# A change to a kernel

A Trainium2 kernel in raw Bass for eight cores. Each change is traced through the code before it is run; then its result is given, and at the end why.

## The inputs

From the reference program:

~~~python
D_MODEL = 1024
BATCH = 4
SEQ = 4096
DEPTH = 4
DEC_BATCH = 8
DEC_SEQ = 32
PAST_LEN = 2048
CHUNK = 64
N_MIXERS = 4
EXPAND = 2
D_INNER = EXPAND * D_MODEL
MLP_BLOCK = 128
MLP_GROUPS = 8
MLP_GROUP_W = D_INNER // MLP_GROUPS
SCONV_W = 3
CCONV_W = 31
POOL_WINDOWS = (2, 4, 8, 16)
POOL_GROUPS = len(POOL_WINDOWS)
POOL_GROUP_W = D_INNER // POOL_GROUPS
POOL_HIST = max(POOL_WINDOWS) - 1
EPS = 1e-6
kernel_name = "hybrid_streaming_encoder_step"
def setup_inputs(seed: int = 0) -> dict:
    key = jax.random.key(seed)
    ks = jax.random.split(key, 32)
    f32 = jnp.float32
    D, E = D_MODEL, D_INNER
    def nrm(k, shape, scale=1.0):
        return jax.random.normal(k, shape, f32) * scale
    return {
        "x_prompt": nrm(ks[0], (BATCH, SEQ, D)),
        "x_sample": nrm(ks[1], (DEC_BATCH, DEC_SEQ, D)),
        "state_conv_b": nrm(ks[2], (DEC_BATCH, SCONV_W - 1, E)),
        "state_conv_c": nrm(ks[3], (DEC_BATCH, CCONV_W - 1, E), 0.5),
        "state_pool_d": nrm(ks[4], (DEC_BATCH, POOL_HIST, E)),
        "c_prompt": nrm(ks[5], (BATCH, D)),
        "c_sample": nrm(ks[6], (DEC_BATCH, D)),
        "w_ada": nrm(ks[7], (DEPTH, D, 3 * D), 0.5 * D ** -0.5),
        "b_ada": nrm(ks[8], (DEPTH, 3 * D), 0.02),
        "g_norm": 1.0 + nrm(ks[9], (DEPTH, D), 0.02),
        "w_in_a": nrm(ks[10], (D, 3 * E), D ** -0.5),
        "ln_a_g": 1.0 + nrm(ks[11], (E,), 0.02),
        "ln_a_b": nrm(ks[12], (E,), 0.02),
        "w_s_a": nrm(ks[13], (MLP_GROUPS, MLP_BLOCK, MLP_BLOCK), MLP_BLOCK ** -0.5),
        "b_s_a": 1.0 + nrm(ks[14], (MLP_GROUPS, MLP_BLOCK), 0.02),
        "w_out_a": nrm(ks[15], (E, D), E ** -0.5),
        "w_in_b": nrm(ks[16], (D, 4 * E), D ** -0.5),
        "w_conv_b": nrm(ks[17], (SCONV_W, E), SCONV_W ** -0.5),
        "w_out_b": nrm(ks[18], (E, D), E ** -0.5),
        "w_in_c": nrm(ks[19], (D, 3 * E), D ** -0.5),
        "w_conv_c": nrm(ks[20], (CCONV_W, E), CCONV_W ** -0.5),
        "b_conv_c": nrm(ks[21], (E,), 0.02),
        "ln_c_g": 1.0 + nrm(ks[22], (E,), 0.02),
        "ln_c_b": nrm(ks[23], (E,), 0.02),
        "w_out_c": nrm(ks[24], (E, D), E ** -0.5),
        "w_in_d": nrm(ks[25], (D, 2 * E), D ** -0.5),
        "w_pool_d": nrm(ks[26], (POOL_GROUPS, POOL_GROUP_W, POOL_GROUP_W), POOL_GROUP_W ** -0.5),
        "scale_pool_d": 1.0 + nrm(ks[27], (E,), 0.1),
        "w_out_d": nrm(ks[28], (E, D), E ** -0.5),
        "g_final": 1.0 + nrm(ks[29], (D,), 0.02),
    }
~~~

## The kernel

This version passes the check below. Parts that the changes do not touch are left out, as marked.

~~~python
import numpy as np
import concourse.bass as bass
import concourse.mybir as mybir
from concourse.bass_utils import run_bass_kernel_spmd
F32 = mybir.dt.float32
BF16 = mybir.dt.bfloat16
ALU = mybir.AluOpType
AF = mybir.ActivationFunctionType
AX = mybir.AxisListType.X
XY = mybir.AxisListType.XY
D = 1024
E = 2048
EPS = 1e-6
HALO = 50
# ... lines 15 to 29 stand in the diff
CST = [("c", 16), ("gn", 32), ("bada", 96), ("gf", 8), ("maskc", 1), ("invc", 64), ("prm", 128), ("st", 16 * 47)]
CST_OFF = {}
_o = 0
for _n, _w in CST:
    CST_OFF[_n] = (_o, _w)
    _o += _w
CST_W = _o
CST_HEAD = 16 + 32 + 96
def span(g, late):
    o = LATE if g == 0 and late else 0
    return HOFF[g] + o, NCOL[g] - o
def v3(v, a):
    return v.rearrange("p (a b) -> p a b", a=a)
def eorder(l):
    return [e for e in range(16) if e not in LAST[l]] + list(LAST[l])
class Signal:
    def __init__(self, nc, name, known):
        self.sem = nc.alloc_semaphore(name)
        self.n = 0
        self.at = {}
        self.known = known.get(name, {})
    def tick(self, *key, by=1):
        self.n += by
        self.at[key] = self.n
        return by
    def __getitem__(self, key):
        return self.known.get(key if isinstance(key, tuple) else (key,), 1)
class Pair:
    def __init__(self, known):
        self.turn = 0
        self.slot = {}
        self.out = {}
        self.held = {}
        self.known = known
    def take(self, key):
        self.turn ^= 1
        self.slot[key] = self.turn
        before = self.held.get(self.turn)
        self.held[self.turn] = key
        return self.turn, before
    def of(self, key):
        return self.known["slot"].get(key, 0)
    def emptied(self, key, signals):
# ... lines 73 to 76 left out
        self.sem = [nc.alloc_semaphore("ring_%d" % i) for i in range(NSLOT)]
# ... lines 78 to 88 left out
        free, place, count, after, k = list(range(NSLOT)), {}, [0] * NSLOT, {}, 0
# ... lines 90 to 112 left out
def build_program(known):
# ... lines 114 to 147 left out
    ps = Pair(known["psum"])
# ... lines 149 to 204 left out
    PS = nc.alloc_psum_tensor("ps", [128, 4096], F32)[:, :]
# ... lines 206 to 210 left out
    def ring_ap(spec):
        i = ring.slot(spec)
        return ringT[:, i * 2048:(i + 1) * 2048]
    def whole(g, sl, late=False):
        return PSB[:, 3 * sl:3 * sl + 3, 0:span(g, late)[1] // 3]
    def pieces(g, sl, late=False):
        W = span(g, late)[1] // 3
        if g == 0:
            return [(PSB[:, 3 * sl:3 * sl + 3, 0:W], 0, span(0, late)[1], 3, 0)]
        t = NPA - 2 * W
        return [(PSB[:, 3 * sl:3 * sl + 2, 0:W], 0, 2 * W, 2, 0),
                (PSB[:, 3 * sl + 2, 0:t], 2 * W, t, 1, 0),
                (PSB[:, 3 * sl + 2, t:t + 32], NPA, 32, 1, 1)]
    def shp(ap, nb):
        return v3(ap, nb) if nb > 1 else ap
    def norm_of(l, g):
        gn, ln = (1, l) if g == 0 else (0, l + 1)
        return gn, ln, 1 if l == 2 else 0
    def norm_span(g, l):
        c0 = 0 if (l == 0 and g == 0) else span(g, l > 2)[0]
        n = XCOL[g] - c0
        return c0, n, n // 3
    def apply_plan(lag):
        return {4: (0, 1, 2), 5: (3, 4), 6: (5, 6), 7: (7,)} if lag else {3: (0,), 4: (1, 2), 5: (3, 4), 6: (5, 6), 7: (7,)}
    RB, QD = 0, 1152
    SCR = {0: 2560, 1: 6528, 3: 8000}
    GV, VN, JK, GBC, WR, LB, RBB, RBS, BBS = 0, 3072, 4096, 4608, 7680, 8192, 8448, 9472, 2048
    W32 = v3(tf(6656, 1024), 8)
    rs_f, rss_f = tf(VN, 1024), tf(JK, 256)
    biasL, biasR, biasRS = tb(LB, 512), tb(RBB, 2048), tb(RBS, 512)
    vn = tb(VN, 2048)
    wr = v3(tb(WR, 1024), 8)
    gbc = tf(GBC, 2048)
    outb = outP[2].rearrange("p a b -> p (a b)").bitcast(BF16)
    gvs, vns, wrs = wrep.bitcast(F32), outb[:, 0:512], v3(outb[:, 512:576], 2)
    w32s = v3(histG.rearrange("p a b -> p (a b)").bitcast(F32)[:, 0:64], 2)
    SO = 24
    fx = stat[:, 0:16]
    wrepT = v3(wrep, 16)
    def blocks0(g):
        if g == 0:
            return [(0, 0, HALO, XTRA)] + [(128 + 128 * i, HALO + 128 * i, 128, 0) for i in range(8)]
        return [(128 * i, 128 * i, 128, 0) for i in range(8)]
# ... lines 254 to 260 stand in the diff
        return base, base + 1088, base + 2176
    SIG, GB, RBUF, WD, SQ, YB = 0, (1088, 1664), (2240, 4480), (6720, 7232), 7744, (8320, 8896)
    ZS = [576 * i for i in range(6)]
    MEAN, RST, TT, FM, FV = 4544, 5632, (3456, 6720, 7808), 8896, 9280
    def geo2(g):
        NI = NCOL[g]
        NC = span(g, True)[1]
        WB = NC if g == 0 else NC + 30
        return NI, NC, NI - NC, NC // 2, WB // 2, WB // 2 + 12
    def even_odd(G, a, n, nb=1):
        return v3(G, 2)[:, :, a // 2:(a + n) // 2].rearrange("p r (b m) -> p b r m", b=nb)
    def pairs(ap, nb=1):
        if nb > 1 and len(ap.shape) == 3:
            return ap.rearrange("p b (m r) -> p b r m", r=2)
        return ap.rearrange("p (b m r) -> p b r m", b=nb, r=2)
    def conv_parts(WC):
        n1 = 352
        n2 = WC - n1
        return [(0, 0, 0, n1, 0), (0, 1, 0, n2, n1), (1, 2, 0, n1, 0), (1, 1, n2, n2, n1)]
    def conv_taps(ci):
        return tb(WD[ci], 1024)
    FOLDS = ((3, 2), (1, 0))
    def fold_specs(q):
        return [("pool", q), ("wT", 2 * q), ("wT", 2 * q + 1)], [("fold", 2 * q), ("fold", 2 * q + 1)]
    PV, SM, DL, PD, H3 = (0, 1152, 2304), (3456, 4608), (5760, 6848), 16, 15
    CORDER3 = [c for gq in (3, 2, 1, 0) for c in range(4 * gq, 4 * gq + 4)]
    pooled = tf(8512, 512)
    WL = NCOL[1] // 3
    QL = WL // 4
    sd_l, bd_l, mk_l = tf(1600, QL), tf(1728, WL), tf(2112, 4)
    def sq_l(d):
        return tb(2176 + 192 * d, WL)
    def tensor(h):
        bank = {}
        def weights(spec):
            ring.ask(spec)
            h.wait_ge(ring.sem[ring.slot(spec)], ring.landed(spec))
            return ring_ap(spec)
        def slot(key):
            sl, before = ps.take(key)
            if before is not None:
                h.wait_ge(*ps.emptied(before, signals))
            return sl
# ... lines 304 to 313 left out
        def inproj(key, g, w, ci, late=False):
            sl = slot(key)
            pr, W = in_pairs(g, w, ci, late)
            steps(sl, W, pr).then_inc(pe.sem, pe.tick(*key))
        def inproj_pair(l, keys, g, ws, late=False):
            sls, before = zip(*[ps.take(k) for k in keys])
            for lo, hi in ((0, HEAD_K), (HEAD_K, 8)):
# ... lines 321 to 379 left out
        def phase0(g):
            for it in range(8):
                spec = ("in0", it, g)
                if it == 0:
                    inproj_pair(0, [("u", g, 0), ("u", g, 1)], g, [(spec, 0), (spec, 1)])
                else:
                    w = v3(weights(spec), 8)
                    for ci in range(2):
                        inproj(("u", g, 2 * it + ci), g, w, ci)
                ring.drop(spec, pe.n)
                ada_hook(0, g, it)
# ... lines 391 to 394 left out
            nb = len(blocks)
            first_bank = notes["first_bank"][g] = 0 if ps.turn == 1 else 4
            def front(bi, nqs):
                hc = blocks[bi][0]
                b0 = first_bank if bi == 0 else 0
                for nq in nqs:
# ... lines 401 to 408 left out
                    for kh in range(2):
# ... lines 410 to 414 left out
                        if bi == nb - 1:
# ... lines 416 to 423 left out
            def back(bi):
# ... lines 425 to 429 left out
                else:
                    h.wait_ge(dve.sem, dve["mix", g, bi - 1, 3])
                if g == 1 and bi == 3:
                    h.wait_ge(dve.sem, dve["s8"])
                if g == 1 and bi == 4:
                    h.wait_ge(dve.sem, dve["mix", 1, "s", 3])
                mix_bias(bi, no, w0, biasR)
                for bk_ in range(4):
                    if bk_ % 2 == 0:
                        h.wait_ge(dve.sem, dve["vn", g, bi, bk_ // 2])
                    if bk_ == 0:
                        h.wait_ge(act.sem, act["wr", g, bi])
                    pv = v3(PSB[:, 4 + bk_, :], 4)
                    for i in range(4):
                        cc = bk_ * 4 + i
                        ins = h.matmul(pv[:, i, 0:no], lhsT=vn[0:128, cc * 128:(cc + 1) * 128], rhs=wr[0:128, cc // 2, w0:w0 + no],
                                       start=False, stop=True, skip_group_check=True)
                    ins.then_inc(pe.sem, pe.tick("mix", g, bi, bk_))
            def sample_front():
                h.wait_ge(act.sem, act["vg", 1, 2, 1])
                for kc in range(8):
                    for nq in range(4):
                        ins = h.matmul(PSB[32 * nq:32 * nq + 32, 2, :], lhsT=hT[:, kc, NPA:NPA + 32], rhs=v3(ring_ap(vspec[nq * 2 + kc // 4]), 4)[:, kc % 4, :],
                                       start=(kc == 0), stop=(kc == 7), skip_group_check=True)
                ins.then_inc(pe.sem, pe.tick("sv"))
            def sample_stats():
                h.wait_ge(dve.sem, dve["mix", 1, 2, 3])
                h.wait_ge(act.sem, act["ssq"])
                h.matmul(PSB[:, 7, 0:2], lhsT=qsum, rhs=stat[:, SO:SO + 2], start=True, stop=True).then_inc(pe.sem, pe.tick("sst"))
            def sample_back():
                h.wait_ge(dve.sem, dve["mix", 1, 3, 3])
                mix_bias("s", 32, 0, biasRS)
                h.wait_ge(dve.sem, dve["vns", 3])
                h.wait_ge(act.sem, act["wrs"])
                for i in range(4):
                    for bk_ in range(4):
                        r = 32 * bk_
                        ins = h.matmul(v3(PSB[:, 4 + bk_, :], 4)[:, i, 0:32], lhsT=vns[r:r + 32, i * 128:(i + 1) * 128], rhs=wrs[r:r + 32, i // 2, :],
                                       start=False, stop=True, skip_group_check=True)
                ins.then_inc(pe.sem, pe.tick("mix", 1, "s", 3))
            for bi in range(nb):
                front(bi, (0, 1))
                if g == 1 and bi == 4:
                    sample_stats()
                if g == 1 and bi == 5:
                    sample_back()
                front(bi, (2, 3))
                if bi:
                    back(bi - 1)
                if g == 1 and bi == 2:
                    sample_front()
            ada_hook(0, g, 8)
            ps.turn = 1
            ps.held = {}
            h.wait_ge(act.sem, act["vg", g, nb - 1, 1])
            for it in range(8):
# ... lines 486 to 495 stand in the diff
                ada_hook(0, g, 9 + it)
        def phase1(g):
            for it in range(8):
                specs = [("in1", b * 8 + it, g) for b in (1, 2, 3, 0)]
                for sp in specs:
                    ring.ask(sp)
                if it == 0:
                    inproj_pair(1, [("cg", g, 0), ("hv", g, 0)], g, [(specs[0], 0), (specs[1], 0)])
                for ci in range(2):
                    c = 2 * it + ci
                    for j, nm in enumerate(("cg", "hv", "z1", "bg")):
                        if c or j > 1:
                            w = weights(specs[j]) if ci == 0 else ring_ap(specs[j])
                            inproj((nm, g, c), g, v3(w, 8), ci)
                for sp, nm in zip(specs, ("cg", "hv", "z1", "bg")):
                    ring.drop(sp, pe.at[nm, g, 2 * it + 1])
                ada_hook(1, g, it)
        def fold(q, k):
            wspec, ospec = fold_specs(q)
            if k == 0:
                for sp in wspec:
                    weights(sp)
                for sp in ospec:
                    ring.ask(sp)
            wp = v3(ring_ap(wspec[0]), 4)
            sl = slot(("fold", q, k))
            for u in range(2):
                d = 2 * k + u
                for cc in range(4):
                    ins = h.matmul(PSB[:, 3 * sl + u, :], lhsT=v3(ring_ap(wspec[1 + cc // 2]), 2)[:, cc % 2, d * 128:(d + 1) * 128], rhs=wp[:, cc, :],
                                   start=(cc == 0), stop=(cc == 3))
            if k == 0:
                for fi in range(4):
                    for cc in range(4):
                        ins = h.matmul(PSB[:, 3 * sl + 2, 16 * fi:16 * fi + 15], lhsT=wp[:, cc, fi * 128:(fi + 1) * 128], rhs=hist3[:, 4 * q + cc, :],
                                       start=(cc == 0), stop=(cc == 3))
            ins.then_inc(pe.sem, pe.tick("fold", q, k))
            if k == 3:
                for sp in wspec + ospec:
                    ring.drop(sp, pe.n)
        def phase2(g):
            NI, NC, CO, HC, WC, RW = geo2(g)
            W = NC // 3
# ... lines 539 to 551 left out
                ins.then_inc(pe.sem, pe.tick("cv", g, c))
            def sums(c):
                h.wait_ge(act.sem, act["sq2", g, c])
                for src, b in ((ysT[:, c, 0:NC], 6), (tb(SQ, NC), 7)):
                    for q in range(3):
                        ins = h.matmul(PSB[32 * q:32 * q + 32, b, 0:W], lhsT=onesE, rhs=src[:, q * W:(q + 1) * W],
                                       start=(c == 0), stop=(c == 15), skip_group_check=True)
                ins.then_inc(pe.sem, pe.tick("sum2", g, c))
            def ztile(c):
                spec = ("in2", 16 + c // 2, g)
                w = v3(weights(spec) if c % 2 == 0 else ring_ap(spec), 8)
                inproj(("z2", g, c), g, w, c % 2, late=True)
                if c % 2:
                    ring.drop(spec, pe.n)
            def bcast(nm, src_o, sig, val):
                sl = slot((nm, g))
                h.wait_ge(sig.sem, val)
                for q in range(3):
                    ins = h.matmul(PSB[:, 3 * sl + q, 0:W], lhsT=sel[32 * q:32 * q + 32, :], rhs=tf(src_o, W)[32 * q:32 * q + 32, :],
                                   start=True, stop=True)
                ins.then_inc(pe.sem, pe.tick(nm, g))
            for i in range(16):
                specs = [("in2", i // 2, g), ("in2", 8 + i // 2, g)]
                for sp in specs:
                    ring.ask(sp)
                if i == 0:
                    inproj_pair(2, [("ag", g, 0), ("a", g, 0)], g, [(specs[1], 0), (specs[0], 0)])
                else:
                    for nm, sp in (("ag", specs[1]), ("a", specs[0])):
                        w = weights(sp) if i % 2 == 0 else ring_ap(sp)
                        inproj((nm, g, i), g, v3(w, 8), i % 2)
                if i % 2 == 1:
                    for sp, nm in zip(specs, ("a", "ag")):
                        ring.drop(sp, pe.at[nm, g, i])
                    ada_hook(2, g, i // 2)
                if i >= 2:
                    conv(i - 2)
                if i >= 5:
                    sums(i - 5)
            qa, qb = FOLDS[g]
            conv(14)
            ztile(0)
            sums(11)
# ... lines 595 to 603 stand in the diff
            ztile(2)
            sums(15)
            ztile(3)
            bcast("mean", FM, dve, dve["mean", g])
            ztile(4)
            fold(qb, 0)
            bcast("rstd", FV, act, act["root2", g])
            ztile(5)
            for c in range(2, 16):
                if c + 4 < 16:
                    ztile(c + 4)
                    ada_hook(2, g, c + 4)
                    if c + 4 in (7, 9, 11):
                        fold(qb, (c - 1) // 2)
        def phase3(g):
            for j, c in enumerate(CORDER3):
                specs = [("wpv", c // 2, g), ("in3", 8 + c // 2, g)]
                for sp in specs:
                    ring.ask(sp)
                if j == 0:
                    inproj_pair(3, [("pv", g, c), ("z3", g, c)], g, [(sp, c % 2) for sp in specs], True)
                else:
                    for nm, sp in (("pv", specs[0]), ("z3", specs[1])):
                        w = weights(sp) if j % 2 == 0 else ring_ap(sp)
                        inproj((nm, g, c), g, v3(w, 8), c % 2, late=True)
                if j % 2 == 1:
                    for sp, nm in zip(specs, ("pv", "z3")):
                        ring.drop(sp, pe.at[nm, g, c])
                    ada_hook(3, g, j // 2)
                    if g == 1 and j // 2 in (2, 4):
                        pooled_rows(j // 2 // 2 - 1)
        def pooled_rows(p):
            specs = [("in3", 4 * p + q) for q in range(4)]
            ws = [v3(weights(sp), 8) for sp in specs]
            h.wait_ge(dve.sem, dve["tail"])
            for kc in range(8):
                for q in range(4):
                    ins = h.matmul(PSB[32 * q:32 * q + 32, 6 + p, 0:256], lhsT=sc32[:, kc, :], rhs=ws[q][:, kc, :],
                                   start=(kc == 0), stop=(kc == 7), skip_group_check=True)
            ins.then_inc(pe.sem, pe.tick("rows", p))
            for sp in specs:
                ring.drop(sp, pe.n)
        def out_phase(l, g):
# ... lines 647 to 655 left out
            for lo, hi in zip(CUTS[l], CUTS[l][1:]):
# ... lines 657 to 752 left out
    def scalar(h):
# ... lines 754 to 758 left out
        def root(g, l):
            q96 = tf(QD, norm_span(g, l)[2])[0:96, :]
            h.wait_ge(dve.sem, dve["rec", g, l])
            h.activation(out=q96, in_=q96, func=AF.Sqrt).then_inc(act.sem, act.tick("root", g, l))
        def bc_out(g, l):
            _, n, W = norm_span(g, l)
            sl = ps.of(("nbc", g, l))
            h.wait_ge(pe.sem, pe["nbc", g, l])
            h.activation(out=v3(tf(RB, n), 3), in_=PSB[:, 3 * sl:3 * sl + 3, 0:W], func=AF.Copy).then_inc(act.sem, act.tick("bc", g, l))
            ps.out[("nbc", g, l)] = ("act", act.n)
        def ada_out(l, part, scr):
            h.wait_ge(pe.sem, pe["ada", l, part])
            h.activation(out=tf(scr, 256), in_=PSB[:, 6, 0:256], func=AF.Copy).then_inc(act.sem, act.tick("ada", l, part))
        def ada_hook(l, g, i):
            tab = ADA.get((l, g), {})
            if i in tab:
                ada_out(*tab[i], SCR[l])
        def phase0(g):
            for c in range(16):
                sl = ps.of(("u", g, c))
                h.wait_ge(pe.sem, pe["u", g, c])
                h.activation(out=v3(ysT[:, c, 0:NCOL[g]], 3), in_=whole(g, sl), func=AF.Gelu).then_inc(act.sem, act.tick("u", g, c))
                ps.out[("u", g, c)] = ("act", act.n)
                if c % 2:
                    ada_hook(0, g, c // 2)
            nb = len(blocks0(g))
            first_bank = known["first_bank"].get(g, 0)
            def front(bi):
                so = (bi % 2) * 10
                b0 = first_bank if bi == 0 else 0
                for hf in range(2):
                    gv = gvh(bi, hf)
                    if g == 0 and bi == 0 and hf == 0:
                        h.wait_ge(dve.sem, dve["biasL"])
                    if 2 * bi + hf >= 3:
                        h.wait_ge(dve.sem, dve[("vn", g) + divmod(2 * bi + hf - 3, 2)])
                    h.wait_ge(pe.sem, pe["v", g, bi, 2 * hf + 1, 1])
                    if hf:
                        h.wait_ge(act.sem, act.n)
                    h.activation(out=gv, in_=PS[:, b0 * 512 + hf * 1024:b0 * 512 + (hf + 1) * 1024], func=AF.Gelu,
                                 accum_out=stat[:, so + hf:so + hf + 1]).then_inc(act.sem, act.tick("vg", g, bi, hf))
                    if g == 0 and bi == 0 and hf == 0:
                        h.wait_ge(dve.sem, dve["lo", "s"])
# ... lines 802 to 807 stand in the diff
                    h.wait_ge(pe.sem, pe["mix", g, bi - 1, 3])
                h.activation(out=wr, in_=W32, func=AF.Copy, scale=stat[:, (bi % 2) * 10 + 6:(bi % 2) * 10 + 7]).then_inc(act.sem, act.tick("wr", g, bi))
            def sample_front():
                h.wait_ge(pe.sem, pe["sv"])
                h.activation(out=gvs, in_=PSB[:, 2, :], func=AF.Gelu, accum_out=stat[:, SO:SO + 1]).then_inc(act.sem, act.tick("sg"))
                h.wait_ge(act.sem, act.n)
                h.activation(out=tb(JK, 512), in_=gvs, func=AF.Square, accum_out=stat[:, SO + 1:SO + 2]).then_inc(act.sem, act.tick("ssq"))
            def sample_scale():
                h.wait_ge(landing("wss"), 64)
                h.wait_ge(pool.sem, pool["rsS"])
                h.activation(out=wrs, in_=w32s, func=AF.Copy, scale=stat[:, SO + 6:SO + 7]).then_inc(act.sem, act.tick("wrs"))
# ... lines 819 to 830 stand in the diff
            for c in range(16):
                z, nz = zt0(g, c)
# ... lines 833 to 843 stand in the diff
            NC = NCOL[g]
            for c in range(16):
                CG = cut1(c)[0]
                sl = ps.of(("cg", g, c))
                if c >= 2:
                    h.wait_ge(dve.sem, dve["ys", 1, g, c - 2])
                h.wait_ge(pe.sem, pe["cg", g, c])
                h.activation(out=v3(tf(CG, NC), 3), in_=whole(g, sl), func=AF.Copy).then_inc(act.sem, act.tick("cg", g, c))
                ps.out[("cg", g, c)] = ("act", act.n)
                sl = ps.of(("z1", g, c))
                h.wait_ge(pe.sem, pe["z1", g, c])
                h.activation(out=v3(ysT[:, c, 0:NC], 3), in_=whole(g, sl), func=AF.Silu).then_inc(act.sem, act.tick("z1", g, c))
                ps.out[("z1", g, c)] = ("act", act.n)
                if c % 2:
                    ada_hook(1, g, c // 2)
        def phase2(g):
            NI, NC, CO, HC, WC, RW = geo2(g)
            W = NC // 3
            def sigmoid(c):
                sl = ps.of(("ag", g, c))
                if c:
                    h.wait_ge(dve.sem, dve["glu" if g else "gl", g, c - 1])
                h.wait_ge(pe.sem, pe["ag", g, c])
                h.activation(out=v3(tf(SIG, NI), 3), in_=whole(g, sl), func=AF.Sigmoid).then_inc(act.sem, act.tick("sig", g, c))
                ps.out[("ag", g, c)] = ("act", act.n)
            def square2(c):
                ci = c % 2
                h.wait_ge(landing("back%d" % ci), 32 * (8 * g + c // 2 + 1))
                if c:
                    h.wait_ge(pe.sem, pe["sum2", g, c - 1])
                h.activation(out=tb(SQ, NC), in_=ysT[:, c, 0:NC], func=AF.Square).then_inc(act.sem, act.tick("sq2", g, c))
            def conv_out(c):
                ci = c % 2
                sl = ps.of(("cv", g, c))
                Y = v3(tb(YB[ci], 2 * HC), 2)
                if 8 * g + c // 2:
                    h.wait_ge(landing("back%d" % ci), 32 * (8 * g + c // 2))
                h.wait_ge(pe.sem, pe["cv", g, c])
                for hf, bk_, at, n, m0 in conv_parts(WC):
                    segs = [(0, n, m0)] if g == 0 or m0 == 0 else [(0, NPA // 2 - m0, m0), (n - 16, 16, NPA // 2)]
                    for o, k, d in segs:
                        h.activation(out=Y[:, hf, d:d + k], in_=PSB[:, 3 * sl + bk_, at + o:at + o + k], func=AF.Identity,
                                     bias=prmT[:, c, (3, 7)[hf]:(3, 7)[hf] + 1]).then_inc(act.sem, act.tick("cv", g, c))
                ps.out[("cv", g, c)] = ("act", act.n)
            def z_out(c):
                sl = ps.of(("z2", g, c))
                if c >= 6:
                    h.wait_ge(dve.sem, dve["ys", 2, g, c - 6])
                h.wait_ge(pe.sem, pe["z2", g, c])
                h.activation(out=v3(tb(ZS[c % 6], NC), 3), in_=whole(g, sl, True), func=AF.Silu).then_inc(act.sem, act.tick("z2", g, c))
                ps.out[("z2", g, c)] = ("act", act.n)
            def bc2(nm, dst):
                sl = ps.of((nm, g))
                h.wait_ge(pe.sem, pe[nm, g])
                h.activation(out=v3(tf(dst, NC), 3), in_=PSB[:, 3 * sl:3 * sl + 3, 0:W], func=AF.Copy).then_inc(act.sem, act.tick(nm, g))
                ps.out[(nm, g)] = ("act", act.n)
            def norm_silu(c):
                t = tf(TT[c % 3], NC)
                h.wait_ge(dve.sem, dve["n2", g, c])
                h.activation(out=ysT[:, c, 0:NC].rearrange("p (m r) -> p r m", r=2), in_=v3(t, 2), func=AF.Silu,
                             scale=prmT[:, c, 4:5], bias=prmT[:, c, 5:6]).then_inc(act.sem, act.tick("n2", g, c))
            def fold_out(q, k):
                sl = ps.of(("fold", q, k))
                h.wait_ge(pe.sem, pe["fold", q, k])
                for hf in range(2):
                    o = v3(ring_ap(("fold", 2 * q + hf)), 8)[:, 2 * k:2 * k + 2, :]
                    h.activation(out=o, in_=PSB[:, 3 * sl:3 * sl + 2, 256 * hf:256 * hf + 256], func=AF.Copy).then_inc(act.sem, act.tick("fold", q, k, hf))
                ps.out[("fold", q, k)] = ("act", act.n)
            for i in range(16):
                sigmoid(i)
                if i % 2:
                    ada_hook(2, g, i // 2)
                if i >= 5:
                    square2(i - 5)
                if i >= 2:
                    conv_out(i - 2)
            qa, qb = FOLDS[g]
            conv_out(14)
# ... lines 922 to 933 stand in the diff
            h.activation(out=tf(FV, W)[0:96, :], in_=tf(FV, W)[0:96, :], func=AF.Sqrt).then_inc(act.sem, act.tick("root2", g))
            warm(AF.Silu, ("z2", g))
            z_out(4)
            bc2("rstd", RST)
            norm_silu(0)
            z_out(5)
            norm_silu(1)
            for c in range(2, 16):
                if c + 4 < 16:
                    z_out(c + 4)
                    ada_hook(2, g, c + 4)
                    if c + 4 in (7, 9, 11):
                        fold_out(qb, (c - 1) // 2)
                norm_silu(c)
        def phase3(g):
            NC = span(g, True)[1]
            wd = H3 + (NC if g == 0 else NC + H3)
            for j, c in enumerate(CORDER3):
                pv = tf(PV[j % 3], PD + wd)[:, PD:PD + wd]
                if j < 3:
                    h.wait_ge(dve.sem, dve["pad", g, j])
                else:
                    h.wait_ge(dve.sem, dve["dl", g, j - 3])
                if g == 1:
                    h.activation(out=pv[:, 0:H3], in_=outP[3][:, c, :], func=AF.Copy).then_inc(act.sem, act.tick("hist", c))
                    h.activation(out=pv[:, H3 + NPA:2 * H3 + NPA], in_=stT[:, c, HS[3]:HS[3] + H3], func=AF.Copy).then_inc(act.sem, act.tick("hist", c, 1))
                sl = ps.of(("pv", g, c))
                h.wait_ge(pe.sem, pe["pv", g, c])
                for src, cc, n, nb, smp in pieces(g, sl, True):
                    h.activation(out=shp(pv[:, H3 + cc + smp * H3:H3 + cc + smp * H3 + n], nb), in_=src, func=AF.Copy).then_inc(act.sem, act.tick("pv", g, c))
                ps.out[("pv", g, c)] = ("act", act.n)
                sl = ps.of(("z3", g, c))
                h.wait_ge(pe.sem, pe["z3", g, c])
                h.activation(out=v3(ysT[:, c, 0:NC], 3), in_=whole(g, sl, True), func=AF.Silu).then_inc(act.sem, act.tick("ys3z", g, c))
                ps.out[("z3", g, c)] = ("act", act.n)
                if j % 2:
                    ada_hook(3, g, j // 2)
                    if g == 1 and j // 2 in (2, 4):
                        p = j // 2 // 2 - 1
                        h.wait_ge(pe.sem, pe["rows", p])
                        h.activation(out=pooled[:, 256 * p:256 * p + 256], in_=PSB[:, 6 + p, 0:256], func=AF.Copy).then_inc(act.sem, act.tick("rows", p))
        def out_phase(l, g):
            gn, ln, lag = norm_of(l, g)
# ... lines 977 to 1028 left out
    def vector(h):
# ... lines 1030 to 1119 left out
        def phase0(g):
            blocks = blocks0(g)
            nb = len(blocks)
            for it in range(8):
                if g == 0 and it == 0:
                    mix_bias()
                ada_hook(0, g, it)
            def row_stats(bi):
# ... lines 1128 to 1138 left out
                for hf in range(2):
                    h.scalar_tensor_tensor(out=vn[:, hf * 1024:(hf + 1) * 1024], in0=gvh(bi, hf), scalar=st(3), in1=gbc[:, hf * 1024:(hf + 1) * 1024],
                                           op0=ALU.subtract, op1=ALU.mult).then_inc(dve.sem, dve.tick("vn", g, bi, hf))
            def gate_u(key, oc, no):
                for bk_ in range(4):
                    y = ysT[:, 4 * bk_:4 * bk_ + 4, oc:oc + no]
                    h.wait_ge(pe.sem, pe["mix", g, key, bk_] if key != "s" else pe["mix", 1, "s", 3])
                    h.tensor_tensor(out=y, in0=v3(PSB[:, 4 + bk_, :], 4)[:, :, 0:no], in1=y, op=ALU.mult).then_inc(dve.sem, dve.tick("mix", g, key, bk_))
            def back(bi):
                gate_u(bi, blocks[bi][1], blocks[bi][2])
            def sample_stats():
                st = lambda i: stat[:, SO + i:SO + i + 1]
                h.wait_ge(pe.sem, pe["sst"])
                h.tensor_scalar(out=st(3), in0=PSB[:, 7, 0:1], scalar1=1.0 / E, scalar2=None, op0=ALU.mult).then_inc(dve.sem, dve.tick("s3"))
                h.tensor_scalar(out=st(8), in0=PSB[:, 7, 1:2], scalar1=1.0 / E, scalar2=EPS, op0=ALU.mult, op1=ALU.add).then_inc(dve.sem, dve.tick("s8"))
                h.wait_ge(dve.sem, dve["s3"])
                h.tensor_scalar(out=st(4), in0=st(3), scalar1=st(3), scalar2=None, op0=ALU.mult).then_inc(dve.sem, dve.tick("s4"))
                h.wait_ge(dve.sem, dve.n)
                h.tensor_scalar(out=st(5), in0=st(8), scalar1=st(4), scalar2=None, op0=ALU.subtract).then_inc(dve.sem, dve.tick("s5"))
                for q in range(4):
                    r = slice(32 * q, 32 * q + 32)
                    h.scalar_tensor_tensor(out=vns[r, :], in0=gvs[r, :], scalar=stat[r, SO + 3:SO + 4], in1=gbc[r, 512 * q:512 * q + 512],
                                           op0=ALU.subtract, op1=ALU.mult).then_inc(dve.sem, dve.tick("vns", q))
            def vrows_work():
                h.wait_ge(pool.sem, pool["rsS"])
                h.tensor_scalar(out=gvs, in0=gvs, scalar1=stat[:, SO + 3:SO + 4], scalar2=stat[:, SO + 6:SO + 7],
                                op0=ALU.subtract, op1=ALU.mult).then_inc(dve.sem, dve.tick("vr0"))
                for q in range(4):
                    r = slice(32 * q, 32 * q + 32)
                    h.wait_ge(dve.sem, dve.n)
                    h.tensor_tensor(out=gvs[r, :], in0=gvs[r, :], in1=gbc[r, 512 * q:512 * q + 512], op=ALU.mult).then_inc(dve.sem, dve.tick("vr1", q))
                h.wait_ge(landing("lnb"), 64)
                h.wait_ge(dve.sem, dve.n)
                h.tensor_tensor(out=gvs, in0=gvs, in1=tf(BBS, 512), op=ALU.add).then_inc(dve.sem, dve.tick("vrows"))
            for bi in range(nb):
                if g == 1 and bi == 4:
                    sample_stats()
                if g == 1 and bi == 5:
                    gate_u("s", NPA, 32)
                if bi == nb - 1:
                    row_stats(bi - 1)
                if bi:
                    back(bi - 1)
                if bi != nb - 2:
                    row_stats(bi)
# ... lines 1184 to 1194 stand in the diff
                    vrows_work()
                if c % 2:
                    ada_hook(0, g, 9 + c // 2)
        def phase1(g):
            NC = NCOL[g]
            H = 2
            wd = NC if g == 0 else NC + H
            for c in range(16):
                CG, P, AC = cut1(c)
                p, a = tf(P, 1088), tf(AC, 1088)
                if g == 0:
                    h.memset(p[:, 0:H], 0.0).then_inc(dve.sem, dve.tick("p0", g, c))
                else:
                    h.tensor_copy(out=p[:, 0:H], in_=outP[1][:, c, :]).then_inc(dve.sem, dve.tick("ph", g, c))
                    h.tensor_copy(out=p[:, H + NPA:2 * H + NPA], in_=stT[:, c, 0:H]).then_inc(dve.sem, dve.tick("p0", g, c))
                sl = ps.of(("hv", g, c))
                h.wait_ge(act.sem, act["cg", g, c])
                h.wait_ge(pe.sem, pe["hv", g, c])
                for src, cc, n, nb, smp in pieces(g, sl):
                    h.tensor_tensor(out=shp(p[:, H + cc + smp * H:H + cc + smp * H + n], nb), in0=shp(tf(CG + cc, n), nb), in1=src,
                                    op=ALU.mult).then_inc(dve.sem, dve.tick("hv", g, c))
                ps.out[("hv", g, c)] = ("dve", dve.n)
                if g == 0:
                    if c == 0:
                        h.wait_ge(landing("cst1"), 16)
                    h.wait_ge(dve.sem, dve.n)
                    h.tensor_scalar_mul(out=p[:, HALO:HALO + H], in0=p[:, HALO:HALO + H], scalar1=maskc[:, 0:1]).then_inc(dve.sem, dve.tick("pm", g, c))
                    h.wait_ge(dve.sem, dve.n)
                    h.tensor_copy(out=outP[1][:, c, :], in_=p[:, NC:NC + H]).then_inc(dve.sem, dve.tick("pt", g, c))
                else:
                    h.wait_ge(dve.sem, dve.n)
                    h.tensor_copy(out=outP[1][:, c, :], in_=p[:, NPA:NPA + H]).then_inc(dve.sem, dve.tick("cb_p", c))
                    h.tensor_copy(out=outS[1][:, c, :], in_=p[:, NC + H:NC + 2 * H]).then_inc(dve.sem, dve.tick("cb_s", c))
                h.tensor_scalar_mul(out=a[:, 0:wd], in0=p[:, 2:2 + wd], scalar1=prmT[:, c, 2:3]).then_inc(dve.sem, dve.tick("t2", g, c))
                for k in (1, 0):
                    h.wait_ge(dve.sem, dve.n)
                    h.scalar_tensor_tensor(out=a[:, 0:wd], in0=p[:, k:k + wd], scalar=prmT[:, c, k:k + 1], in1=a[:, 0:wd],
                                           op0=ALU.mult, op1=ALU.add).then_inc(dve.sem, dve.tick("tap", g, c, k))
                sl = ps.of(("bg", g, c))
                h.wait_ge(pe.sem, pe["bg", g, c])
                h.wait_ge(dve.sem, dve.n)
                for src, cc, n, nb, smp in pieces(g, sl):
                    h.tensor_tensor(out=shp(tf(CG + cc, n), nb), in0=shp(a[:, cc + smp * H:cc + smp * H + n], nb), in1=src,
# ... lines 1238 to 1244 left out
        def phase2(g):
# ... lines 1246 to 1252 left out
            def glu(c):
# ... lines 1254 to 1267 left out
                for src, cc, n, nb, smp in pieces(g, sl):
                    h.tensor_tensor(out=even_odd(G, H + cc + smp * H, n, nb), in0=pairs(tf(SIG + cc, n), nb), in1=pairs(src, nb),
# ... lines 1270 to 1359 left out
        def phase3(g):
            NC = span(g, True)[1]
            HL = HALO - LATE
# ... lines 1363 to 1510 left out
    def gpsimd(h):
# ... lines 1512 to 1526 left out
        def phase0(g):
            for it in range(8):
                refill(("in0", it, g))
                ada_hook(0, g, it)
            nb = len(blocks0(g))
# ... lines 1532 to 1535 left out
            for bi in range(nb):
# ... lines 1537 to 1539 left out
                if bi == nb - 1:
# ... lines 1541 to 1545 left out
                if bi != nb - 2:
                    rsqrt(bi)
            for it in range(8):
                refill(("in0", 16 + it, g))
                ada_hook(0, g, 9 + it)
        def phase1(g):
            for it in range(8):
                for b in (1, 2, 3, 0):
                    refill(("in1", b * 8 + it, g))
                if g == 0 and it == 0:
                    h.wait_ge(landing("vrows"), 64)
                    h.dma_start(out=wrep, in_=wrep_d).then_inc(landing("wrep"), 16)
                ada_hook(1, g, it)
# ... lines 1559 to 1569 left out
        def phase2(g):
            NI, NC, CO, HC, WC, RW = geo2(g)
            def ztile(c):
                if c % 2:
                    refill(("in2", 16 + c // 2, g))
# ... lines 1575 to 1591 left out
            ztile(0)
            ztile(1)
            fold_end(qa)
            for c in range(2, 6):
                ztile(c)
            for c in range(2, 16):
                if c + 4 < 16:
                    ztile(c + 4)
# ... lines 1600 to 1625 left out
    def sync(h):
        def phase0(g):
# ... lines 1628 to 1640 left out
            else:
                h.wait_ge(dve.sem, dve["vn", 1, 7, 1])
# ... lines 1643 to 1803 left out
~~~

## The check

Each version is built for the chip and then run in the instruction-level simulator with its race detector on. The run must end, and the outputs must be finite and agree with the reference within bounds. A version can fail by a data race, a semaphore race, a deadlock, NaN or inf, wrong values, a read of memory that it has not written, or a refusal by the build. The simulator fills memory that was never written with NaN and refuses most reads of bytes that still belong to an earlier tile.

## Change 1, to the kernel above

~~~diff
--- before.py
+++ after.py
@@ -15,15 +15,15 @@
 XTRA = 128 - HALO
 NPA = 1024
 NCOL = (HALO + NPA, NPA + 32)
-LATE = 18
+LATE = 30
 HOFF = (XTRA, 0)
 XCOL = (XTRA + NCOL[0], NCOL[1])
-HEAD_K = 6
+HEAD_K = 4
 NSLOT = 8
 GW = 1120
 HIST = {1: 2, 2: 30, 3: 15}
 HS = {1: 0, 2: 2, 3: 32}
-CUTS = {0: (0, 12, 16), 1: (0, 12, 16), 2: (0, 8, 11, 13, 16), 3: (0, 12, 16)}
+CUTS = {0: (0, 10, 16), 1: (0, 10, 16), 2: (0, 8, 11, 13, 16), 3: (0, 10, 16)}
 LAST = {0: (12, 13, 14, 15), 1: (12, 13, 14, 15), 2: (12, 13, 14, 15), 3: (0, 1, 2, 3)}
 ADA = {(0, 0): {12: (0, 2)}, (0, 1): {1: (1, 0), 3: (1, 1)}, (1, 0): {1: (1, 2), 3: (2, 2), 5: (2, 0)},
        (1, 1): {1: (2, 1), 3: (3, 0), 5: (3, 1)}, (3, 0): {3: (3, 2)}}
@@ -254,7 +254,7 @@
     def gvh(bi, hf):
         return tf(GV + ((2 * bi + hf) % 3) * 1024, 1024)
     def zt0(g, c):
-        t = [0, 576, 1152, 1728] if g == 0 else [6656, RBB, RBB + 544]
+        t = [0, 576, 1152, 1728] if g == 0 else [1056, 528, 0]
         return tb(t[c % len(t)], NCOL[g]), len(t)
     def cut1(c):
         base = (c % 2) * 3264
@@ -486,10 +486,14 @@
                 spec = ("in0", 16 + it, g)
                 w = v3(weights(spec), 8)
                 for ci in range(2):
-                    if it == 1 and ci == 0:
-                        h.wait_ge(dve.sem, dve["mix", g, nb - 1, 1])
-                    inproj(("z0", g, 2 * it + ci), g, w, ci)
-                    if it + ci == 0:
+                    c = 2 * it + ci
+                    if c == 1:
+                        h.wait_ge(dve.sem, dve["mix", g, nb - 2, 1])
+                    if c == 4:
+                        h.wait_ge(dve.sem, dve["mix", g, nb - 1, 3])
+                    inproj(("z0", g, c), g, w, ci)
+                    if c == 2:
+                        h.wait_ge(act.sem, act["z0", g, 1])
                         back(nb - 1)
                         ps.turn = 1
                 ring.drop(spec, pe.n)
@@ -595,9 +599,9 @@
             fold(qa, 0)
             sums(12)
             fold(qa, 1)
+            ztile(1)
             conv(15)
             fold(qa, 2)
-            ztile(1)
             sums(13)
             fold(qa, 3)
             sums(14)
@@ -802,6 +806,8 @@
                     h.wait_ge(act.sem, act.n)
                     h.activation(out=tb(JK, 1024), in_=gv, func=AF.Square,
                                  accum_out=stat[:, so + 2 + hf * 6:so + 3 + hf * 6]).then_inc(act.sem, act.tick("vsq", g, bi, hf))
+                    if bi == nb - 1 and hf == 0:
+                        scale_w(bi - 1)
             def scale_w(bi):
                 h.wait_ge(pool.sem, pool["rs", g, bi])
                 if bi:
@@ -819,12 +825,10 @@
             for bi in range(nb):
                 if g == 1 and bi == 4:
                     sample_scale()
-                if bi == nb - 1:
-                    scale_w(bi - 1)
                 front(bi)
                 if g == 1 and bi == 2:
                     sample_front()
-                if bi != nb - 2:
+                if bi < nb - 2:
                     scale_w(bi)
                 if bi == nb - 1:
                     warm(AF.Silu, ("z0", g))
@@ -833,11 +837,13 @@
                 sl = ps.of(("z0", g, c))
                 if c >= nz:
                     h.wait_ge(dve.sem, dve["ys", 0, g, c - nz])
-                if c == 0:
-                    h.wait_ge(act.sem, act["wr", g, nb - 1])
+                if c < 2:
+                    h.wait_ge(dve.sem, dve["vn", g, nb - 2 + c, 1])
                 h.wait_ge(pe.sem, pe["z0", g, c])
                 h.activation(out=v3(z, 3), in_=whole(g, sl), func=AF.Silu).then_inc(act.sem, act.tick("z0", g, c))
                 ps.out[("z0", g, c)] = ("act", act.n)
+                if c == 0:
+                    scale_w(nb - 1)
                 if c % 2:
                     ada_hook(0, g, 9 + c // 2)
         def phase1(g):
@@ -922,12 +928,12 @@
             square2(11)
             z_out(0)
             square2(12)
+            square2(13)
+            z_out(1)
             conv_out(15)
-            z_out(1)
-            square2(13)
             square2(14)
+            square2(15)
             z_out(2)
-            square2(15)
             z_out(3)
             bc2("mean", MEAN)
             h.wait_ge(dve.sem, dve["var", g])
@@ -1184,11 +1190,11 @@
             ada_hook(0, g, 8)
             for c in range(16):
                 z, _ = zt0(g, c)
-                if c == 1:
-                    h.wait_ge(dve.sem, dve["mix", g, nb - 1, 0])
+                if c == 3:
+                    h.wait_ge(dve.sem, dve["mix", g, nb - 1, 3])
                 h.wait_ge(act.sem, act["z0", g, c])
                 h.tensor_tensor(out=ysT[:, c, 0:NCOL[g]], in0=ysT[:, c, 0:NCOL[g]], in1=z, op=ALU.mult).then_inc(dve.sem, dve.tick("ys", 0, g, c))
-                if c == 0:
+                if c == 2:
                     h.wait_ge(dve.sem, dve.n)
                     back(nb - 1)
                 if g == 1 and c == 4:
~~~

### Trace

**Step 1. The diff, hunk by hunk.**
- Constants: `LATE` 18→30 and `HEAD_K` 6→4. `CUTS` for layers 0, 1, 3 go 12→10.
- `zt0`: for g=1 the z tiles move to words 1056, 528, 0 of the scratch (in `GV`).
- PE z0 loop: the last block's `back` moves from after c=0 to after c=2; waits on `mix` and `act["z0",g,1]` change.
- PE phase 2: `ztile(1)` goes before `conv(15)`.
- ACT `front`/`scale_w`: block nb-2's scale moves inside the last `front`, block nb-1's to after z0 c=0. The wait on `wr` becomes waits on `vn`.
- ACT phase 2: `square2(13)`, `z_out(1)` go before `conv_out(15)`, and `square2(15)` before `z_out(2)`.
- DVE z loop: the last `back` moves from after c=0 to after c=2.

**Step 2. PSUM slots in the z0 loop.** `ps.turn = 1` with empty `held`: c=0 takes slot 0 (banks 0-2), c=1 slot 1 (banks 3-5), c=2 slot 0 again after ACT empties c=0. Is c=1 safe over the block banks? Bank 3 was last read by `vg` of the last block, awaited before the loop. Banks 4 and 5 were last read by DVE for block nb-2, and `dve["mix", g, nb - 2, 1]` covers bk_ 0 and 1. DVE may still read banks 6 and 7, which c=1 does not touch.

After c=2 PE waits for `act["z0", g, 1]`, so banks 3-5 are drained, and `back` itself waits for `mix` nb-2, 3 before writing banks 4-7. Turn resets to 1: c=3 takes slot 0 behind ("z0",g,2), c=4 slot 1 after `mix` nb-1, 3. No bank has two users. Old takes after the reset: 15; new: 13; both odd, so the closing turn is unchanged.

**Step 3. Does that loop deadlock?** ACT: z0 0, `wr` nb-1, z0 1, z0 2. z0 0 needs PE's z0 0 and `vn` (nb-2,1). `scale_w(nb-1)` needs the pool's `rs` and PE's `mix` nb-2, both upstream. z0 1 needs `vn` (nb-1,1), which DVE issues before its z loop. PE's `back` needs that `wr`, already ahead of z0 1 on ACT. DVE does ys 0, 1, 2, then waits for PE's `mix`; PE needs no ys before c=4. For g=1, ACT's c=3 needs ys 0, already done. Progress holds.

**Step 4. `scale_w(nb-2)` inside the last `front`.** Could `vg` (nb-1,0), now ahead of it, need something behind it? That wait is `vn` at index 2nb-5, or (nb-3,1), which is earlier work. PE's last `front` needs no `wr`; PE's `back(nb-2)` follows. DVE's `row_stats(nb-2)` precedes `back(nb-2)`, so `rs` can arrive. The hf=1 `vg` waits for `vn` (nb-2,0), not gated by `wr`. The statistics of the two blocks sit at opposite parities. `nb - 3`'s `mix` is awaited before `wr` is rewritten. Each block still gets one scale.

**Step 5. z tiles over GV.** Slots are 1024 words.
- g=0, nb=9: final indices are 15→slot 0 (7,1), 16→slot 1, 17→slot 2 (8,1). z tile 0 is words 0-537, in slot 0, behind `vn` (7,1). Tile 1 is 576-1113, entering slot 1, behind `vn` (8,1). Later tiles follow that wait.
- g=1, nb=8: index 13→slot 1 (6,1), 14→slot 2, 15→slot 0 (7,1). Tile 0 is 1056-1584, only slot 1, behind `vn` (6,1). Tile 1 is 528-1056 and tile 2 is 0-528, behind `vn` (7,1).

`BBS` at 2048 is clear. The dropped wait on `wr` protected W32 and the bias rows from the old g=1 tiles, and no new tile reaches them. `RB` and `QD` now overlap g=1's tiles, but ACT's `root` waits for DVE's `rec`, a count above every ys tick. The first writer of `QD` is in lines left out.

**Step 6. DVE values.** ys for c=0-2 multiplies by z before the last block's gate. Multiplication commutes, `h.wait_ge(dve.sem, dve.n)` orders gate after ys, and c=3 waits for `mix` nb-1, 3. Could the output matmul take c=0-2 at their ys tick, before the gate? PE waited for `mix` nb-1, 3 at c=4, ahead of the output phase. The ada use of bank 6 at it=3 also follows it.

**Step 7. Phase 2 order.** PE: conv 14, z0, sums 11, fold 0, sums 12, fold 1, z1, conv 15, fold 2, sums 13, fold 3, sums 14, z2, sums 15, z3. ACT: conv_out 14, sq 11, z0, sq 12, sq 13, z1, conv_out 15, sq 14, sq 15, z2, z3. `square2(13)` needs sums 12, which PE reaches before z1. Fold 2 reuses z1's slot, and `z_out(1)` needs only PE's z1. Fold 3 needs conv_out 15, then sums 14 needs sq 14, which needs sums 13: all earlier. `square2(15)` needs the return of conv 15, already issued, and sums 14. No cycle. Drains of folds qa are in lines left out.

**Step 8. `z_out(1)` before `conv_out(15)`: what does it overwrite?** ZS[1] is 576 to at most 1104: the tail of SIG and 16 words of GB[0] at 1088. GB[0] last holds channel 14; `conv_out(14)` already waited for cv 14, whose operands came from that buffer. SIG's last reader is glu 15, which emptied ("a",g,15), the slot cv 14 took. So both are ordered. ZS[2], ending at 1680, reaches GB[1] at 1664, but `z_out(2)` stays behind `conv_out(15)`.

**Step 9. `LATE` = 30.** g=0 NC is 1044, W 348, HC 522, n2 170; all divide as needed, and 2·170 = 340 fits a bank. Does the halo suffice? The 31-tap conv from column 30 reads columns from 0; columns 0 and 1 lack layer 1's history, touching outputs 30 and 31. Layer 3 needs 15 columns before 50, from 35. `HL` is 20, above 15. The left padding of G shrinks from 12 to 0 if it is 30 - CO. Whether some instruction would then be zero wide stands in lines left out.

**Step 10. `HEAD_K`, `CUTS`.** Both split K loops at other points; layer 2 already cuts at 8, 11, 13, so 10 needs no special alignment. The bodies are left out.

**Step 11. Weighing.** No printed line yields a fault. The riskiest new access is z0 c=1 in banks 3-5 while the last gate is outstanding, closed by `dve["mix", g, nb - 2, 1]` before it and `act["z0", g, 1]` after it. The remaining doubt is the zero-width padding under `LATE` = 30. The forecast is a pass.

Verdict before the run: it passes the check (chance of passing: 77 in 100).

### Result

The version passed the check. It also gave the right result on a Trainium2 chip.

## Why change 1 passed

A near version failed with a data race:

~~~text
PsumBankConflict: PSUM bank conflict (core 0): PE WRITE(ps) and the earlier DVE READ(ps) both use PSUM bank 6, partitions 0-31, and nothing orders them: the earlier instruction is DVE instruction #172 and engine PE is only synchronized with DVE instructions through #171.
Prior Instruction I-19129 : DVE TensorTensor out=[dt.bfloat16@ysT_set+9538:[[17184, 128], [1074, 4], [1, 128]]] in=[dt.float32@ps_set+3072:[[4096, 128], [1, 512]], dt.bfloat16@ysT_set+9538:[[17184, 128], [1074, 4], [1, 128]]] op=AluOpType.mult  update:S[dve]++1
[cut]
~~~

From that version to this one:

~~~diff
--- before.py
+++ after.py
@@ -491,5 +491,5 @@
                         h.wait_ge(dve.sem, dve["mix", g, nb - 2, 1])
                     if c == 4:
-                        h.wait_ge(dve.sem, dve["mix", g, nb - 1, 1])
+                        h.wait_ge(dve.sem, dve["mix", g, nb - 1, 3])
                     inproj(("z0", g, c), g, w, ci)
                     if c == 2:
~~~

The weak place is bank 6, which the message names. DVE gates the last block through `PSB[:, 4 + bk_, :]`, and the `ADA` table puts `(0, 2)` at hook 12 of layer 0, g=0. PE runs that hook at it=3 through `ada_hook(0, g, 9 + it)`; ACT reads its result from `PSB[:, 6, 0:256]`.

Before the change, DVE gated after c=0. PE's c=7 reused the slot of c=5, whose ACT drain waited for ys 1, a count above the gate's four. Now the gate follows ys 2, so that chain stops short of it. The first ys after the gate is ys 3; ACT needs it for z0 7, whose slot PE reuses only at c=9.

At c=4 the wait on `dve["mix", g, nb - 1, 3]` covers all four gate reads before it=3. In the near version the index was 1. Its message names bank 6 (ps_set+3072, 3072/512 = 6) and ysT offset 9538 = 8·1074 + 946: bk_ 2 of g=0's last block, at column 50+896. PE was synchronized through #171; the read is #172, consistent with waiting for bk_ 1 only. The PE writer is cut; the ada matmul is likely.

The deciding rule comes from the message: cross-engine accesses to one bank must be ordered. The Trainium skill's PSUM page agrees, per bank and quadrant.

The trace in hindsight. The forecast was right. Step 6 decided it: the wait at c=4 precedes "the ada use of bank 6 at it=3". It did not notice that moving the gate removed the old cover through ys 1, and step 11 named c=1 in banks 3-5 as riskiest, not bank 6.

Step 5: "`BBS` at 2048 is clear" is false as a general statement: g=0's tile 3 runs from 1728 to 2264. It holds for g=1, whose tiles end before 1584, and g=0's tiles are unchanged. The same step credits the dropped wait on `wr` with protecting the bias rows as well. That wait was for ACT's own scale and guarded W32; the old g=1 tiles at `RBB` were written only after `pe["z0", g, 1]`, which PE issued after `back(nb - 1)`.

Steps 5 (writer of `QD`), 7 (fold drains), 9 (padding) and 10 (K loops) rested on left-out lines. The pass settles, for this run, the doubt over `LATE` = 30 and shows no deadlock.

To carry over. When a PSUM read is moved later on one engine, recheck each later writer of each of its banks, since a slot-reuse chain that covered the old place may no longer reach it; make the wait cover the last bank read, not only the banks of the next slot.
